# A change to a kernel

A Trainium2 kernel in raw Bass. Each change is traced through the code before it is run; then its result is given, and at the end why.

## The inputs

From the reference program:

~~~python
D_MODEL = 1024
BATCH = 1
SEQ = 256
DEPTH = 2
GRID_W = 64
CTX_LEN = 256
RWKV_HEADS = 8
RWKV_HEAD_DIM = 64
RWKV_WIDTH = RWKV_HEADS * RWKV_HEAD_DIM
DECAY_LORA = 64
AAA_LORA = 64
GATE_LORA = 128
N_DIR = 2
GN_EPS = 64e-5
MLA_HEADS = 8
QK_NOPE = 64
QK_ROPE = 32
QK_HEAD = QK_NOPE + QK_ROPE
V_HEAD = 64
MLA_WIDTH = MLA_HEADS * V_HEAD
Q_LORA = 384
KV_LORA = 128
ROPE_AXIS = QK_ROPE // 2
ROPE_THETA = 10000.0
Q_BLOCK = 128
FNO_GROUPS = 8
FNO_GROUP_DIM = 64
FNO_WIDTH = FNO_GROUPS * FNO_GROUP_DIM
N_BRANCH = 3
N_RWKV_IN = 3 * RWKV_WIDTH + N_DIR * DECAY_LORA + N_DIR * AAA_LORA + GATE_LORA
N_MLA_IN = Q_LORA + KV_LORA + QK_ROPE
N_IN = N_RWKV_IN + N_MLA_IN + FNO_WIDTH + N_BRANCH * D_MODEL
IN_SPLITS = (N_RWKV_IN, N_RWKV_IN + N_MLA_IN, N_RWKV_IN + N_MLA_IN + FNO_WIDTH)
FFN_HIDDEN = ((8 * D_MODEL + 3 * 256 - 1) // (3 * 256)) * 256
RMS_EPS = 1e-6
kernel_name = "hybrid_rwkv7_mla_fnet_dit_block"
~~~

The reference program's inputs, by name, type and shape:

~~~text
x: float32 [1, 256, 1024]
c: float32 [1, 1024]
ctx: float32 [1, 256, 1024]
c_ctx: float32 [1024]
w_mod: float32 [2, 1024, 6144]
b_mod: float32 [2, 6144]
g_norm1: float32 [2, 1024]
w_in: float32 [2, 1024, 6048]
mu_prev: float32 [2, 1920]
mu_next: float32 [2, 1920]
w0: float32 [2, 2, 512]
w2: float32 [2, 2, 64, 512]
a0: float32 [2, 2, 512]
a2: float32 [2, 2, 64, 512]
k_k: float32 [2, 512]
k_a: float32 [2, 512]
r_k: float32 [2, 8, 64]
g2: float32 [2, 128, 512]
gn_w: float32 [2, 512]
gn_b: float32 [2, 512]
w_rwkv_o: float32 [2, 512, 1024]
g_cq: float32 [2, 384]
g_ckv: float32 [2, 128]
w_uq: float32 [2, 384, 768]
w_ukv: float32 [2, 128, 1024]
g_qn: float32 [2, 96]
g_kn: float32 [2, 96]
w_mla_o: float32 [2, 512, 1024]
w_fno: float32 [2, 512, 1024]
w_out: float32 [2, 1024, 1024]
g_norm2: float32 [2, 1024]
w_ffn_in: float32 [2, 1024, 5632]
w_ffn_out: float32 [2, 2816, 1024]
~~~

## The kernel

This version passes the check below. Parts that the changes do not touch are left out, as marked.

~~~python
from contextlib import ExitStack
import concourse.bass as bass
import numpy as np
from concourse import mybir
FP32 = mybir.dt.float32
FP32R = mybir.dt.float32r
ACT = mybir.ActivationFunctionType
ALU = mybir.AluOpType
AX = mybir.AxisListType
P = 128
D = 1024
DT = D // P
SEQ = 256
CTX = 256
TOK = CTX + SEQ
# ... lines 16 to 18 left out
HD = 64
PAIRS = HEADS // 2
WIDTH = HEADS * HD
NDIR = 2
# ... lines 23 to 25 left out
QK_NOPE, QK_ROPE = 64, 32
QK = QK_NOPE + QK_ROPE
VH = 64
# ... lines 29 to 37 left out
RMS_EPS = 1e-6
GN_EPS = 64e-5
KAPPA = float(np.exp(-0.5))
# ... lines 41 to 46 stand in the diff
CHUNK_W = SLOT // 2
VEC_ROWS = [("g_norm1", 8), ("g_norm2", 8), ("mu_prev", 15), ("mu_next", 15), ("w0", 8), ("a0", 8),
            ("k_k", 4), ("k_a", 4), ("r_k", 4), ("gn_w", 4), ("gn_b", 4), ("g_cq", 3), ("g_ckv", 1)]
VEC_AT = {}
# ... lines 51 to 56 left out
def shape_constants():
    f = np.float32
    out = {}
    out["ident"] = np.eye(P, dtype=f)
    out["head_ones"] = np.kron(np.eye(2), np.ones((HD, HD))).astype(f)
    n = np.arange(HD)
    ang = 2 * np.pi * ((n[:, None] * n[None, :]) % HD) / HD
    pick = np.zeros((PAIRS, 2, HD, HEADS))
# ... lines 65 to 67 left out
    out["pick_heads"] = pick.transpose(1, 0, 2).reshape(P, PAIRS * HEADS).astype(f)
    out["spread_heads"] = pick.transpose(2, 0, 1).reshape(HEADS, PAIRS * P).astype(f)
    out["dft_feature"] = np.concatenate([np.kron(np.eye(2), np.cos(ang)), np.kron(np.eye(2), np.sin(ang))],
                                        axis=1).astype(f)
    t = np.arange(SEQ)
    ang = 2 * np.pi * ((t[:, None] * t[None, :]) % SEQ) / SEQ
    norm = 1.0 / np.sqrt(SEQ * HD)
    out["dft_token"] = np.concatenate([np.cos(ang) * norm, -np.sin(ang) * norm], axis=1).astype(f)
    inv = 10000.0 ** (-np.arange(0, ROPE_AXIS, 2, dtype=np.float64) / ROPE_AXIS)
    cos, sin = np.ones((QK, SEQ)), np.zeros((QK, SEQ))
    rot = np.zeros((QK, QK))
    h = ROPE_AXIS // 2
    for axis, pos in enumerate((t // GRID_W, t % GRID_W)):
        a = pos[None, :] * inv[:, None]
        lo = QK_NOPE + axis * ROPE_AXIS
        for part in (0, h):
            cos[lo + part:lo + part + h] = np.cos(a)
            sin[lo + part:lo + part + h] = np.sin(a)
        for i in range(h):
            rot[lo + h + i, lo + i] = -1.0
            rot[lo + i, lo + h + i] = 1.0
# ... lines 89 to 109 stand in the diff
    every = []
    def __init__(self, ctx, nc, name):
        self.sem = ctx.enter_context(nc.semaphore(name))
        self.base = 0
        self.made = 0
        Signal.every.append(self)
    def mark(self, ins):
        self.made += Signal.trips
        return ins.then_inc(self.sem, 1)
# ... lines 119 to 134 left out
def build_in(ctx, nc, ins, out):
    def sb(name, shape):
        return ctx.enter_context(nc.sbuf_tensor(name, shape, FP32))
    def sig(name):
        return Signal(ctx, nc, name)
    X = sb("X", [P, DT, TOK])
# ... lines 141 to 152 stand in the diff
    silu_c = sb("silu_c", [P, DT, 2])
    mod = sb("mod", [P, 6, DT, 2])
    scale_1 = sb("scale_1", [P, DT, 2])
    scale_2 = sb("scale_2", [P, DT, 2])
    mu_self = sb("mu_self", [P, Z_TILES])
    ka_rest = sb("ka_rest", [P, PAIRS])
    g_head = sb("g_head", [QK, 2])
    w2_sb = sb("w2_sb", [P, WIDTH])
    a2_sb = sb("a2_sb", [P, WIDTH])
    g2_sb = sb("g2_sb", [P, WIDTH])
    DEC = [sb(f"decay_{d}", [HD, HEADS]) for d in range(NDIR)]
    DEC_KEPT = [sb(f"decay_kept_{d}", [HD, HEADS]) for d in range(NDIR)]
    BANK = ctx.enter_context(nc.psum_tensor("BANK", [P, 8, 512], FP32))
    arena = (nc.sbuf_base + 63) // 64 * 64
    arena_n = (nc.sbuf_usable_end - arena) // 64 * 16
    def place(name, at, n, dtype=FP32):
        return nc.alloc_sbuf_tensor_at(name, [P, n], dtype, offset=arena + 4 * at)[:]
    def parts(name, at, tiles, n=TOK):
        return [place(f"{name}_{x}", at + i * tiles * n, tiles * n, FP32R).rearrange("p (k t) -> p k t", t=n)
                for i, x in enumerate(("high", "low"))]
# ... lines 173 to 178 left out
    HS = parts("H", H0, DT)
    WS2 = parts("W", W0, CHUNKS, CHUNK_W)
    def carve(mem, at, *shape):
# ... lines 182 to 184 left out
        flat = mem[:, at:at + n]
# ... lines 186 to 190 left out
    def v(name, i):
        at = VEC_AT[name][0] + i
        return vec[:, at:at + 1]
# ... lines 194 to 263 left out
        def high_ahead(self, act, before=None):
# ... lines 265 to 269 left out
        def low_ahead(self, dve, before=None):
# ... lines 271 to 322 left out
    class Modulation:
# ... lines 324 to 356 left out
        def take(self, act, a):
            act.wait_ge(*mod_used(DT * (a + 1)))
            mod_summed.mark(nc.scalar.activation(MOD_ROWS[:, self.supers[a]], BANK[:, self.banks[a]], ACT.Copy))
    def pad_condition(pool):
        padded.mark(nc.gpsimd.memset(silu_wide, 0.0))
    def widen_condition(act):
        act.wait_ge(*padded(1))
        wide_ready.mark(nc.scalar.activation(silu_wide[:, :, 0:2], silu_c[:], ACT.Copy))
    def finish_modulation(dve, session):
        steps = 0
        for a, g in enumerate(session.supers):
            at = slice(16 * g, 16 * (g + 1))
            dve.wait_ge(*mod_turned(a + 1))
            mod_kept.mark(nc.vector.tensor_tensor(flat_mod[:, at], session.sums(a).rearrange("p (m s) -> p m s", s=2),
                                                  bmod[:, at].unsqueeze(2).to_broadcast([P, 16, 2]), ALU.add))
            if g != 1:
                which, dst, name = (1, scale_1, "g_norm1") if g == 0 else (4, scale_2, "g_norm2")
                at = VEC_AT[name][0]
                dve.wait_ge(*mod_kept(a + 1))
                mod_step.mark(nc.vector.tensor_scalar(dst[:], mod[:, which], 1.0, None, ALU.add))
                steps += 1
                dve.wait_ge(*mod_step(steps))
                nc.vector.tensor_tensor(dst[:], dst[:], vec[:, at:at + DT].unsqueeze(2).to_broadcast([P, DT, 2]), ALU.mult)
    def load_vectors(pool, l):
        pool.dma_start(vec_rows[0:N_BMOD, 0, :], ins["b_mod"][l].rearrange("(k p) -> k p", p=P)).then_inc(rows_in, 16)
        for name, k in VEC_ROWS:
            at = VEC_AT[name][0]
# ... lines 384 to 386 left out
            pool.dma_start(vec_rows[at:at + k, 1, :], src.rearrange("(k p) -> k p", p=P)).then_inc(rows_in, 16)
# ... lines 388 to 398 left out
    def keep_vectors(dve, banks):
# ... lines 400 to 405 left out
        vec_kept.mark(nc.vector.tensor_tensor(mu_self[:], vec[:, mp:mp + Z_TILES], vec[:, mn:mn + Z_TILES], ALU.add))
        ka = VEC_AT["k_a"][0]
        nc.vector.tensor_scalar(ka_rest[:], vec[:, ka:ka + PAIRS], -1.0, 1.0, ALU.mult, ALU.add)
        dve.wait_ge(*vec_kept(3))
# ... lines 410 to 418 stand in the diff
            @block.sync
            def _(sp):
# ... lines 421 to 430 left out
                for dst, name in CONSTS:
# ... lines 432 to 441 left out
            def _(pe):
# ... lines 443 to 458 left out
                pe.wait_ge(consts_in, 16 * len(CONSTS))
# ... lines 460 to 476 left out
    def norm(scale, shift, t0, ahead, banks, save=False):
# ... lines 478 to 604 left out
    def features(session):
# ... lines 606 to 612 left out
        with stage() as block:
# ... lines 614 to 708 left out
            def _(dve):
                def scan_gates(d, j):
                    dve.wait_ge(*gate_ready(NDIR * j + d + 1))
                    scaled.mark(nc.vector.tensor_tensor_scan(INCL[d][:, j], chunk_start, EXCL[d][:, j], 0.0, ALU.mult, ALU.add))
# ... lines 713 to 733 left out
    HALF = PAIRS * HD
    free = [(r_flat, 0, SLOTS * SLOT), (WORK, Z_W * TOK, Z_G * TOK), (WORK, WORK_USED, WORK_N)]
    def scratch(*shape):
        n = 1
        for s in shape:
            n *= s
        for i, (mem, at, end) in enumerate(free):
            if at + n <= end:
                free[i] = (mem, at + n, end)
                return carve(mem, at, *shape)
        raise ValueError(f"no room for {shape}: {[(a, e) for _, a, e in free]}")
# ... lines 745 to 751 stand in the diff
    BK_TOK = [scratch(HEADS, HD) for _ in range(NDIR)]
    ARB = [scratch(HEADS, HD) for _ in range(NDIR)]
# ... lines 754 to 762 stand in the diff
    s_exp = sig("exps_ready")
    s_exp_used = [sig(f"exps_used_{i}") for i in range(2)]
    s_qr = [sig(f"qr_ready_{d}") for d in range(NDIR)]
    s_ops = [sig(f"operands_ready_{d}") for d in range(NDIR)]
    s_qr2 = [sig(f"qr_kept_{d}") for d in range(NDIR)]
    s_gram = [sig(f"gram_{d}") for d in range(NDIR)]
    s_lts = [sig(f"lt_kept_{d}") for d in range(NDIR)]
# ... lines 770 to 775 left out
    s_lm = [sig(f"level_mask_{d}") for d in range(NDIR)]
    s_x1 = [sig(f"x1_product_{d}") for d in range(NDIR)]
    s_x1_out = [sig(f"x1_out_{d}") for d in range(NDIR)]
    s_tx = [sig(f"merge_product_{d}") for d in range(NDIR)]
    s_t = [sig(f"inverse_merged_{d}") for d in range(NDIR)]
    s_w = [sig(f"w_product_{d}") for d in range(NDIR)]
    s_w_out = [sig(f"w_out_{d}") for d in range(NDIR)]
    s_sa_v = [sig(f"values_doubled_{d}") for d in range(NDIR)]
    s_sa = [sig(f"sa_product_{d}") for d in range(NDIR)]
    s_sa_out = [sig(f"sa_out_{d}") for d in range(NDIR)]
    s_y = [sig(f"y_product_{d}") for d in range(NDIR)]
    s_add = [sig(f"state_product_decayed_{d}") for d in range(NDIR)]
    s_ds = [sig(f"state_product_{d}") for d in range(NDIR)]
    s_y_out = [sig(f"y_added_{d}") for d in range(NDIR)]
    s_sd = [sig(f"state_decayed_{d}") for d in range(NDIR)]
    s_st = [sig(f"state_new_{d}") for d in range(NDIR)]
    s_init = sig("state_cleared")
# ... lines 793 to 800 stand in the diff
            for s in scan_signals:
                sp.sem_inc(s.sem, 1)
# ... lines 803 to 811 stand in the diff
    def scan(context_y):
        y0 = 0 if context_y else N
# ... lines 814 to 816 left out
        def run(eng, step):
            for first, end, need_y in ((0, N, context_y), (N, STEPS - 1, True)):
                Signal.trips = end - first
                with eng.Fori(first, end) as i:
                    step(i, need_y, True)
# ... lines 822 to 828 stand in the diff
        later_half = lambda d: first_half(1 - d)
        def of_head(h, half):
            return slice(h * HD + half.start, h * HD + half.stop)
        B_L, B_LT, B_G, B_S = 0, 1, 2, 3
# ... lines 833 to 838 stand in the diff
                def operands(i, t, d):
                    pool.wait_ge(*at_step(s_gram[d], i, 3))
# ... lines 841 to 843 left out
                    s_ops[d].mark(nc.gpsimd.tensor_tensor(BK[d][:, :, 1], KD[d][:, :, bass.ds(t, CHUNK)], EXPS[d][:, 2], ALU.mult))
                def step(i, need_y, more):
                    t = [tokens(pool, d, i + 1) for d in range(NDIR)] if more else None
                    for d in range(NDIR):
                        pool.wait_ge(*at_step(s_st[d], i))
                        pool.wait_ge(*at_step(s_exp, i, 2, d + 1))
                        hold(pool, "pool")
# ... lines 851 to 861 stand in the diff
                pool.wait_ge(*s_init(1))
                for d in range(NDIR):
# ... lines 864 to 867 left out
            def _(act):
                def exps(i, t, d):
# ... lines 870 to 873 left out
                    at = bass.ds(t, CHUNK)
                    e = EXPS[d]
                    excl = EXCL[0][:, :, at] if d == 0 else EXPO[:, 1]
                    incl = INCL[0][:, :, at] if d == 0 else EXPO[:, 0]
                    nc.scalar.activation(e[:, 0], excl, ACT.Exp, scale=-KAPPA)
                    nc.scalar.activation(e[:, 1], incl, ACT.Exp, scale=-KAPPA)
                    nc.scalar.activation(e[:, 2], incl, ACT.Exp, scale=KAPPA)
                    act.wait_ge(*at_step(s_sd[d], i))
                    for h, rows in enumerate((UP, DOWN)):
                        last = nc.scalar.activation(DEC[d][:].rearrange("p (j h) -> p j h", h=2)[:, :, h:h + 1],
                                                    INCL[d][rows, :, bass.ds(t + (CHUNK - 1), 1)], ACT.Exp, scale=-KAPPA)
                    s_exp.mark(last)
                def step(i, need_y, more):
                    here = [tokens(act, d, i) for d in range(NDIR)]
                    t = [tokens(act, d, i + 1) for d in range(NDIR)] if more else None
                    def bk_token_major(d):
                        act.wait_ge(*at_step(s_bk_turned[d], i, 1, 1))
                        act.wait_ge(*at_step(s_ds[d], i))
# ... lines 892 to 899 stand in the diff
                    bk_token_major(0)
# ... lines 901 to 908 stand in the diff
                            exps(i + 1, t[l // 2 - 1], l // 2 - 1)
                        if l in (1, 3):
                            d = (l - 1) // 2
                            act.wait_ge(*at_step(s_v_turned[d], i, 1, 1))
                            act.wait_ge(*at_step(s_ds[d], i))
                            s_v_tok[d].mark(nc.scalar.activation(STATE_V[d][DOWN].rearrange("p g t -> p (g t)"), BANK[DOWN, 4 * d + B_S], ACT.Copy))
                        if l >= 4:
                            d = l - 4
                            act.wait_ge(*at_step(s_v_tok[d], i, 1, 1))
                            s_sa_v[d].mark(nc.scalar.activation(SA_V[d][DOWN].rearrange("p g t -> p (g t)"), BANK[DOWN, 4 * d + B_S], ACT.Copy))
                    for d in range(NDIR):
                        act.wait_ge(*at_step(s_w[d], i, 1, 1))
                        s_w_out[d].mark(nc.scalar.activation(WS[d], pairs(4 * d + B_L, 0), ACT.Copy))
                    for d in range(NDIR):
                        act.wait_ge(*at_step(s_sa[d], i, 1, 1))
                        for h, rows in enumerate((UP, DOWN)):
                            last = nc.scalar.activation(by_head(SA_V[d][UP], h), pairs(4 * d + B_LT, 0)[rows], ACT.Copy, scale=-1.0)
                        s_sa_out[d].mark(last)
# ... lines 927 to 930 left out
            def _(dve):
                def exponents(i, t):
                    at = bass.ds(t, CHUNK)
                    whole = INCL[1][:, :, bass.ds(t + (CHUNK - 1), 1)].to_broadcast([P, PAIRS, CHUNK])
                    dve.wait_ge(*at_step(s_exp, i, 2))
                    hold(dve, "dve")
                    nc.vector.tensor_tensor(EXPO[:, 0], whole, EXCL[1][:, :, at], ALU.subtract)
                    s_expo.mark(nc.vector.tensor_tensor(EXPO[:, 1], whole, INCL[1][:, :, at], ALU.subtract))
                def operands(i, t, d):
                    at = bass.ds(t, CHUNK)
                    e = EXPS[d]
                    dve.wait_ge(*at_step(s_exp, i, 2, d + 1))
                    dve.wait_ge(*at_step(s_gram[d], i, 3))
                    dve.wait_ge(*at_step(s_bk_tok[d], i))
                    hold(dve, "dve")
                    nc.vector.tensor_tensor(BK[d][:, :, 0], BB[d][:, :, at], e[:, 2], ALU.mult)
                    nc.vector.tensor_tensor(QR[d][:, :, 0], KK[:, :, at], e[:, 0], ALU.mult)
                    s_qr[d].mark(nc.vector.tensor_tensor(QR[d][:, :, 1], Z[:, Z_R:Z_R + PAIRS, at], e[:, 1], ALU.mult))
                def keep(i, d):
                    dve.wait_ge(*at_step(s_ds[d], i))
                    dve.wait_ge(*at_step(s_qr[d], i, 1, 1))
                    for h, rows in enumerate((UP, DOWN)):
                        last = nc.vector.tensor_copy(by_head(QRG[d][UP], h), QR[d][rows])
                    s_qr2[d].mark(last)
                def step(i, need_y, more):
                    here = [tokens(dve, d, i) for d in range(NDIR)] if need_y else None
                    t = [tokens(dve, d, i + 1) for d in range(NDIR)] if more else None
                    def gram_out(d):
                        dve.wait_ge(*at_step(s_gram[d], i, 3, 3))
                        for h, rows in enumerate((UP, DOWN)):
# ... lines 961 to 994 stand in the diff
                            keep(i, l - 1)
                        if more and l == 3:
# ... lines 997 to 1000 left out
                    if need_y:
                        dve.wait_ge(*y_clear(1))
                        for d in range(NDIR):
                            at = bass.ds(here[d], CHUNK)
                            dve.wait_ge(*at_step(s_y[d], i - y0, 1, 1))
                            dve.wait_ge(*at_step(s_y_out[1 - d], i - y0, 1, d))
                            hold(dve, "dve")
                            s_y_out[d].mark(nc.vector.tensor_tensor(Y[:, :, at], Y[:, :, at], pairs(4 * d + B_G, 0), ALU.add))
                    for d in range(NDIR):
                        dve.wait_ge(*at_step(s_sd[d], i, 1, 1))
                        dve.wait_ge(*at_step(s_ds[d], i, 1, 1))
                        s_add[d].mark(nc.vector.tensor_tensor(STATE_V[d][UP], BANK[UP, 4 * d + B_S].rearrange("p (g t) -> p g t", g=HEADS),
# ... lines 1013 to 1018 stand in the diff
                for d in range(NDIR):
                    operands(0, chunk_of(d, 0), d)
                run(dve, step)
            @block.tensor
            def _(pe):
                def each(bank, at, width, lhs, rhs, stride=None):
                    stride = stride or width
                    for j in range(PAIRS):
                        for rows in (UP, DOWN):
                            last = nc.tensor.matmul(BANK[rows, bank, at + j * stride:at + j * stride + width],
                                                    lhs(j)[rows], rhs(j)[rows], start=True, stop=True)
# ... lines 1030 to 1052 stand in the diff
                        hold(pe)
                        s_gram[d].mark(each(bank + B_G, 0, 2 * HD, lambda j: BK[d][:, j, 1], qr))
                    for d in range(NDIR):
                        pe.wait_ge(*at_step(s_add[d], i))
                        hold(pe)
                        for j in range(PAIRS):
                            last = nc.tensor.transpose(BANK[:, 4 * d + B_S, j * P:(j + 1) * P], BK[d][:, j].rearrange("p q t -> p (q t)"), ident[:])
                        s_bk_turned[d].mark(last)
                    for l in range(1, LEVELS):
                        if l in (1, 3):
# ... lines 1063 to 1065 left out
                            hold(pe)
                            for j in range(PAIRS):
                                last = nc.tensor.transpose(BANK[:, 4 * d + B_S, j * P:(j + 1) * P], VF[d][:, j].rearrange("p q t -> p (q t)"), ident[:])
# ... lines 1069 to 1090 stand in the diff
                        pe.wait_ge(*at_step(s_v_tok[d], i, 1, 1))
                        pe.wait_ge(*at_step(s_st[d], i))
                        hold(pe)
                        for g, j, rows in heads():
                            last = nc.tensor.matmul(BANK[rows, 4 * d + B_L, j * HD:(j + 1) * HD], QRG[d][:, g, 0], STATE_V[d][:, g],
                                                    start=True, stop=True)
                        s_w[d].mark(last)
                    if need_y:
                        for d in range(NDIR):
                            for g, j, rows in heads():
                                nc.tensor.matmul(BANK[rows, 4 * d + B_G, j * HD:(j + 1) * HD], STATE_V[d][:, g], QRG[d][:, g, 1],
                                                 start=(j == 0), stop=False)
# ... lines 1103 to 1110 stand in the diff
                            hold(pe)
                            for g, j, rows in heads():
                                last = nc.tensor.matmul(BANK[rows, 4 * d + B_G, j * HD:(j + 1) * HD], SA_V[d][UP, g], ARB[d][UP, g],
                                                        start=False, stop=(j == PAIRS - 1))
                            s_y[d].mark(last)
                    for d in range(NDIR):
                        pe.wait_ge(*at_step(s_sa_out[d], i, 1, 1))
# ... lines 1118 to 1120 left out
                        for g, j, rows in heads():
                            last = nc.tensor.matmul(BANK[UP, 4 * d + B_S, g * HD:(g + 1) * HD], BK_TOK[d][:, g], SA_V[d][:, g],
                                                    start=True, stop=True)
                        s_ds[d].mark(last)
# ... lines 1125 to 1129 left out
    O_R = parts("o_rwkv", OR0, PAIRS)
    def rwkv_output(l, t0, ahead):
# ... lines 1132 to 1137 left out
        with stage() as block:
# ... lines 1139 to 1145 left out
            def _(pe):
                for j in range(PAIRS):
                    sums.mark(nc.tensor.matmul(BANK[:, j, 0:n], head_ones[:], Y[:, j, t0:], start=True, stop=True))
                for j in range(PAIRS):
                    pe.wait_ge(*scaled(j + 1))
                    product.mark(nc.tensor.matmul(BANK[:, 4 + j, 0:n], head_ones[:], A1[:, j, t0:], start=True, stop=True))
# ... lines 1152 to 1164 left out
            def _(act):
# ... lines 1166 to 1170 left out
                for j in range(PAIRS):
                    act.wait_ge(*gate_ready(j + 1))
                    high_ready.mark(nc.scalar.activation(O_R[0][:, j, t0:], A4[:, j, t0:], ACT.Copy))
            @block.vector
            def _(dve):
                c = 0
                for j in range(PAIRS):
                    dve_sig.mark(nc.vector.tensor_tensor(A1[:, j, t0:], KD[0][:, j, t0:], KD[1][:, j, t0:], ALU.add))
# ... lines 1179 to 1227 left out
    def mla_project(l, w, ahead):
        groups = (((3,), KV_LORA, "g_ckv"), ((2, 0, 1), Q_LORA, "g_cq"))
        sq = carve(WORK, 5 * TOK, 6, TOK)
        with stage() as block:
# ... lines 1232 to 1235 left out
            def _(pe):
# ... lines 1237 to 1242 left out
                for c, m in enumerate(MLA_ORDER):
                    wm = w.arrived(pe, c)
                    rows = P if m < 4 else QK_ROPE
# ... lines 1246 to 1253 left out
            def _(act):
# ... lines 1255 to 1259 left out
                for c, m in enumerate(MLA_ORDER):
                    rows = P if m < 4 else QK_ROPE
# ... lines 1262 to 1270 left out
            def _(dve):
                def scale(g):
# ... lines 1273 to 1289 left out
    Q_SCALE = carve(WORK, M1 + 4 * TOK + 256, 2, HEADS, 4)
    def mla_heads(l, tq, loads):
# ... lines 1292 to 1304 left out
        with stage() as block:
# ... lines 1306 to 1373 left out
            def _(act):
# ... lines 1375 to 1378 left out
                for u in range(U):
                    h = u % HEADS
                    t = tq if is_q(u) else 0
                    rows = slice(0, QK if is_q(u) else QK_NOPE)
# ... lines 1383 to 1444 left out
    def attention(tq, ahead):
# ... lines 1446 to 1452 left out
        with stage() as block:
# ... lines 1454 to 1457 left out
            def _(pe):
                for u in range(-2, U + 2):
# ... lines 1460 to 1465 left out
                    if u >= 2:
                        h, q = units[u - 2]
                        rows = slice((h % 2) * VH, (h % 2 + 1) * VH)
# ... lines 1469 to 1484 left out
            def _(dve):
                c = 0
                for u in range(-1, U + 2):
# ... lines 1488 to 1500 left out
                    if u >= 2:
                        h, q = units[u - 2]
                        rows = slice((h % 2) * VH, (h % 2 + 1) * VH)
# ... lines 1504 to 1509 left out
            def _(act):
                for u in range(U + 1):
                    if u < U:
# ... lines 1513 to 1516 left out
                        squares.mark(nc.scalar.activation(PR(u)[:, 0:keys(u)], BANK[:, SCORES[u % 4], 0:keys(u)], ACT.Exp, bias=stat[:, 1, u:u + 1],
                                                          scale=Q_SCALE[:, 0, h, q:q + 1], accum_out=stat[:, 2, 2 * u:2 * u + 1]))
# ... lines 1519 to 1798 left out
    HALF_CHUNKS = FT // 2
    def ffn_out_weights(l):
# ... lines 1801 to 1806 left out
        def used(c):
            x, at = divmod(c, HALF_CHUNKS)
            return product(4 * (x + 1)) if at == HALF_CHUNKS - 1 else slot_used(c + 1 - x)
        return Chunks(sources, chunks, used)
    def ffn_out(l, t0, w, session, ahead):
# ... lines 1812 to 1818 left out
        with stage() as block:
# ... lines 1820 to 1843 left out
            def _(pe):
                for c in range(2 * HALF_CHUNKS):
                    x, at = divmod(c, HALF_CHUNKS)
# ... lines 1847 to 1960 left out
~~~

## The check

Each version is built for the chip and then run in the instruction-level simulator with its race detector on. The run must end, and the outputs must be finite and agree with the reference within bounds. A version can fail by a data race, a semaphore race, a deadlock, NaN or inf, wrong values, a read of memory that it has not written, or a refusal by the build. The simulator fills memory that was never written with NaN and refuses most reads of bytes that still belong to an earlier tile.

## Change 1, to the kernel above

~~~diff
--- before.py
+++ after.py
@@ -41,6 +41,7 @@
 CHUNK = 64
 SEG_CHUNKS = SEQ // CHUNK
 LEVELS = 6
+BLOCK = 32
 SLOTS = 3
 SLOT = 2048
 CHUNKS = 3
@@ -89,21 +90,22 @@
     out["rope"] = np.concatenate([cos, sin, rot], axis=1).astype(f)
     r, c = np.arange(HD)[:, None], np.arange(HD)[None, :]
     stack = lambda m: np.concatenate([m, m], axis=0)
-    masks = []
+    masks, block_masks = [], []
     for d in range(NDIR):
         earlier = (lambda a, b: a < b) if d == 0 else (lambda a, b: a > b)
         level = []
-        for l in range(LEVELS):
+        for l in range(LEVELS - 1):
             b = 1 << l
             same = (r // (2 * b) == c // (2 * b)) & (r // b != c // b)
             level.append(same & earlier(r, c))
         strict_t = earlier(r, c)
         incl_t = strict_t | (r == c)
         parts = [-(level[0].T.astype(f)), -(level[0].astype(f))] + [m.astype(f) for m in level[1:]]
-        parts += [strict_t.astype(f), incl_t.astype(f)]
-        masks.append(np.concatenate([stack(m) for m in parts], axis=1))
+        block_masks += [np.concatenate([m[0:BLOCK, 0:BLOCK]] * (P // BLOCK), axis=0) for m in parts]
+        masks += [stack(strict_t.astype(f)), stack(incl_t.astype(f))]
     out["masks"] = np.concatenate(masks, axis=1).astype(f)
-    out["eye_heads"] = stack(np.eye(HD)).astype(f)
+    out["block_masks"] = np.concatenate(block_masks, axis=1).astype(f)
+    out["eye_blocks"] = np.concatenate([np.eye(BLOCK)] * (P // BLOCK), axis=0).astype(f)
     return out
 class Signal:
     trips = 1
@@ -141,12 +143,13 @@
     ident = sb("ident", [P, P])
     ones = sb("ones", [P, P])
     head_ones = sb("head_ones", [P, P])
-    eye_heads = sb("eye_heads", [P, HD])
+    eye_blocks = sb("eye_blocks", [P, BLOCK])
     pick_heads = sb("pick_heads", [P, PAIRS, HEADS])
     spread_heads = sb("spread_heads", [HEADS, PAIRS, P])
     rope = sb("rope", [QK, 2 * SEQ + QK])
     pick = sb("pick", [QK, 4 * HEADS])
-    masks = sb("masks", [P, NDIR, LEVELS + 3, HD])
+    masks = sb("masks", [P, NDIR, 2, HD])
+    block_masks = sb("block_masks", [P, NDIR, LEVELS, BLOCK])
     vec_rows = sb("vec_rows", [P, 2, P])
     vec = sb("vec", [P, N_VEC])
     bmod = sb("bmod", [P, N_BMOD])
@@ -410,9 +413,10 @@
         nc.vector.tensor_scalar(mu_self[:], mu_self[:], -1.0, 1.0, ALU.mult, ALU.add)
     tokens = carve(WORK, 0, 4, D)
     c_rows = carve(WORK, 4 * D, P)[0:2 * DT]
-    CONSTS = ((head_ones[:], "head_ones"), (eye_heads[:], "eye_heads"), (rope[:], "rope"),
+    CONSTS = ((head_ones[:], "head_ones"), (eye_blocks[:], "eye_blocks"), (rope[:], "rope"),
               (pick_heads[:].rearrange("p j g -> p (j g)"), "pick_heads"), (spread_heads[:].rearrange("g j p -> g (j p)"), "spread_heads"),
-              (masks[:].rearrange("p d m n -> p (d m n)"), "masks"))
+              (masks[:].rearrange("p d m n -> p (d m n)"), "masks"),
+              (block_masks[:].rearrange("p d m n -> p (d m n)"), "block_masks"))
     X_BANKS = (0, 1, 3, 7)
     def opening(session, ahead):
         with stage() as block:
@@ -745,7 +749,7 @@
     QR = [scratch(PAIRS, 2, HD) for _ in range(NDIR)]
     BK = [scratch(PAIRS, 2, HD) for _ in range(NDIR)]
     VF = [scratch(PAIRS, 2, HD) for _ in range(NDIR)]
-    T2 = [scratch(2, PAIRS, HD) for _ in range(NDIR)]
+    T2 = [scratch(3, PAIRS, BLOCK) for _ in range(NDIR)]
     QRG = [scratch(HEADS, 2, HD) for _ in range(NDIR)]
     STATE_V = [scratch(HEADS, HD) for _ in range(NDIR)]
     SA_V = [scratch(HEADS, HD) for _ in range(NDIR)]
@@ -754,9 +758,9 @@
     SD = [scratch(HEADS, HD) for _ in range(NDIR)]
     EXPO = scratch(2, PAIRS, HD)
     EXPS = [scratch(3, PAIRS, HD) for _ in range(NDIR)]
-    LTS = [scratch(PAIRS, HD) for _ in range(NDIR)]
-    LM = [scratch(PAIRS, HD) for _ in range(NDIR)]
-    X1 = [scratch(PAIRS, HD) for _ in range(NDIR)]
+    LTS = [scratch(2, PAIRS, BLOCK) for _ in range(NDIR)]
+    LM = [scratch(PAIRS, BLOCK) for _ in range(NDIR)]
+    X1 = [scratch(PAIRS, BLOCK) for _ in range(NDIR)]
     WS = [scratch(PAIRS, HD) for _ in range(NDIR)]
     UP, DOWN = slice(0, HD), slice(HD, P)
     s_expo = sig("exponents_ready")
@@ -793,8 +797,9 @@
     y_clear = sig("y_cleared")
     s_first = [sig(f"first_level_{d}") for d in range(NDIR)]
     s_arb = [sig(f"arb_kept_{d}") for d in range(NDIR)]
+    s_later = [sig(f"later_block_kept_{d}") for d in range(NDIR)]
     scan_signals = [s_expo, s_exp, s_init, *s_qr, *s_ops, *s_qr2, *s_gram, *s_lts, *s_gram_out, *s_bk_tok, *s_bk_turned, *s_v_turned, *s_add, *s_v, *s_v_tok, *s_sa_v, *s_lm, *s_x1, *s_x1_out,
-                    *s_tx, *s_t, *s_w, *s_w_out, *s_sa, *s_sa_out, *s_y, *s_ds, *s_y_out, *s_sd, *s_st, *s_first, *s_arb]
+                    *s_tx, *s_t, *s_w, *s_w_out, *s_sa, *s_sa_out, *s_y, *s_ds, *s_y_out, *s_sd, *s_st, *s_first, *s_arb, *s_later]
     with stage() as block:
         @block.sync
         def _(sp):
@@ -803,9 +808,10 @@
                 s.made += 1
     Signal.end_stage()
     NL = LEVELS - 1
+    NM = NL - 1
     N = SEG_CHUNKS
     def lanes(mask):
-        return mask.unsqueeze(1).to_broadcast([P, PAIRS, HD])
+        return mask.unsqueeze(1).to_broadcast([P, PAIRS, BLOCK])
     STEPS = 2 * N
     def chunk_of(d, i):
         return CHUNK * i if d == 0 else (CHUNK * (N - 1) + (TOK - CHUNK) * i) % TOK
@@ -822,7 +828,7 @@
                 Signal.trips = 1
             step(STEPS - 1, True, False)
         def level_mask(d, l):
-            return masks[:, d, 1 + l]
+            return block_masks[:, d, 1 + l]
         def at_step(s, i, k=1, n=0):
             return s.sem, s.base + k * i + n
         first_half = lambda d: slice(HD // 2 * d, HD // 2 * (d + 1))
@@ -833,6 +839,9 @@
         by_head = lambda tile, h: (tile.rearrange("p (j h) t -> p j h t", h=2)[:, :, h] if len(tile.shape) == 3 else
                                    tile.rearrange("p (j h) q t -> p j h q t", h=2)[:, :, h])
         pairs = lambda bank, a: BANK[:, bank, a:a + HALF].rearrange("p (j t) -> p j t", j=PAIRS)
+        BLOCKS = PAIRS * BLOCK
+        blocks = lambda bank, a: BANK[:, bank, a:a + BLOCKS].rearrange("p (j t) -> p j t", j=PAIRS)
+        near = lambda d: HALF + BLOCKS * d
         with stage() as block:
             @block.gpsimd
             def _(pool):
@@ -851,11 +860,11 @@
                         nc.gpsimd.tensor_copy(DEC_KEPT[d][:], DEC[d][:])
                         s_sd[d].mark(nc.gpsimd.tensor_tensor(SD[d][UP], STATE_V[d][UP], DEC[d][:].unsqueeze(2).to_broadcast([HD, HEADS, HD]), ALU.mult))
                     for l in range(1, LEVELS):
-                        for d in range(NDIR):
+                        for d in range(NDIR if l < NL else 0):
                             if l == 1:
                                 pool.wait_ge(*at_step(s_lts[d], i, 1, 1))
                             pool.wait_ge(*at_step(s_x1[d], i, NL, l - 1))
-                            s_lm[d].mark(nc.gpsimd.tensor_tensor(LM[d], LTS[d], lanes(level_mask(d, l)), ALU.mult))
+                            s_lm[d].mark(nc.gpsimd.tensor_tensor(LM[d], LTS[d][:, d], lanes(level_mask(d, l)), ALU.mult))
                         if more and l in (3, 5):
                             d = (l - 3) // 2
                             operands(i + 1, t[d], d)
@@ -892,8 +901,9 @@
                         s_bk_tok[d].mark(nc.scalar.activation(BK_TOK[d].rearrange("p g t -> p (g t)"), BANK[:, 4 * d + B_S], ACT.Copy))
                     for d in range(NDIR):
                         act.wait_ge(*at_step(s_gram[d], i, 3, 1))
-                        act.wait_ge(*at_step(s_lm[d], i, NL))
-                        s_lts[d].mark(nc.scalar.activation(LTS[d], BANK[:, 4 * d + B_LT].rearrange("p (j q t) -> p j q t", j=PAIRS, q=2)[:, :, 0], ACT.Copy))
+                        act.wait_ge(*at_step(s_lm[d], i, NM))
+                        act.wait_ge(*at_step(s_x1[d], i, NL))
+                        s_lts[d].mark(nc.scalar.activation(LTS[d].rearrange("p q j t -> p (q j t)"), BANK[:, 4 * d + B_LT, HALF:2 * HALF], ACT.Copy))
                         act.wait_ge(*at_step(s_v_tok[d], i))
                         v_here = Z[:, Z_V:Z_V + PAIRS, bass.ds(here[d], CHUNK)]
                         s_v[d].mark(nc.scalar.activation(VF[d], v_here.unsqueeze(2).to_broadcast([P, PAIRS, 2, HD]), ACT.Copy))
@@ -901,8 +911,14 @@
                     for l in range(1, LEVELS):
                         for d in range(NDIR):
                             act.wait_ge(*at_step(s_x1[d], i, NL, l))
-                            cols = slice(0, HD) if l < NL else first_half(d)
-                            s_x1_out[d].mark(nc.scalar.activation(X1[d][:, :, cols], pairs(4 * d + B_L, 0)[:, :, cols], ACT.Copy))
+                            s_x1_out[d].mark(nc.scalar.activation(X1[d], blocks(4 * d + B_L, 0), ACT.Copy, scale=1.0 if l < NL else -1.0))
+                        for d in range(NDIR if l == NL else 0):
+                            act.wait_ge(*at_step(s_t[d], i, LEVELS, NL))
+                            act.wait_ge(*at_step(s_sa[d], i))
+                            for h in range(2):
+                                rows = of_head(h, later_half(d))
+                                last = nc.scalar.activation(T2[d][rows, 2], T2[d][rows, 1], ACT.Copy)
+                            s_later[d].mark(last)
                         if l == 1:
                             bk_token_major(1)
                         if more and l in (2, 4):
@@ -961,34 +977,33 @@
                             last = nc.vector.tensor_tensor(
                                 by_head(QRG[d][DOWN], h).rearrange("p j q t -> p j (q t)"),
                                 BANK[rows, 4 * d + B_G].rearrange("p (j n) -> p j n", j=PAIRS),
-                                masks[rows, d, LEVELS + 1:LEVELS + 3].rearrange("p q t -> p (q t)").unsqueeze(1).to_broadcast([HD, PAIRS, 2 * HD]),
+                                masks[rows, d].rearrange("p q t -> p (q t)").unsqueeze(1).to_broadcast([HD, PAIRS, 2 * HD]),
                                 ALU.mult)
                         s_gram_out[d].mark(last)
                     for d in range(NDIR):
-                        both = BANK[:, 4 * d + B_L:4 * d + B_LT + 1].rearrange("p b (j n) -> p b j n", j=PAIRS)[:, :, :, 0:HD]
+                        both = BANK[:, 4 * d + B_L:4 * d + B_LT + 1, near(d):near(d) + BLOCKS].rearrange("p b (j n) -> p b j n", j=PAIRS)
+                        start = T2[d][:, 0:2]
                         dve.wait_ge(*at_step(s_lts[d], i, 1, 1))
                         dve.wait_ge(*at_step(s_gram[d], i, 3, 2))
-                        s_first[d].mark(nc.vector.tensor_tensor(T2[d], both, masks[:, d, 0:2].unsqueeze(2).to_broadcast([P, 2, PAIRS, HD]), ALU.mult))
+                        s_first[d].mark(nc.vector.tensor_tensor(start, both, block_masks[:, d, 0:2].unsqueeze(2).to_broadcast([P, 2, PAIRS, BLOCK]), ALU.mult))
                         dve.wait_ge(*at_step(s_first[d], i, 1, 1))
-                        s_t[d].mark(nc.vector.tensor_tensor(T2[d].rearrange("p q j t -> p (q j) t"), T2[d].rearrange("p q j t -> p (q j) t"),
-                                                            eye_heads[:].unsqueeze(1).to_broadcast([P, 2 * PAIRS, HD]), ALU.add))
-                        lt = BANK[:, 4 * d + B_LT].rearrange("p (j q t) -> p j q t", j=PAIRS, q=2)
+                        s_t[d].mark(nc.vector.tensor_tensor(start.rearrange("p q j t -> p (q j) t"), start.rearrange("p q j t -> p (q j) t"),
+                                                            eye_blocks[:].unsqueeze(1).to_broadcast([P, 2 * PAIRS, BLOCK]), ALU.add))
                         for h, rows in enumerate((UP, DOWN)):
-                            last = nc.vector.tensor_tensor(by_head(ARB[d][UP], h), lt[rows, :, 1],
-                                                           masks[rows, d, LEVELS + 2].unsqueeze(1).to_broadcast([HD, PAIRS, HD]), ALU.mult)
+                            last = nc.vector.tensor_tensor(by_head(ARB[d][UP], h), pairs(4 * d + B_LT, 0)[rows],
+                                                           masks[rows, d, 1].unsqueeze(1).to_broadcast([HD, PAIRS, HD]), ALU.mult)
                         s_arb[d].mark(last)
                     for l in range(1, LEVELS):
                         for d in range(NDIR):
                             dve.wait_ge(*at_step(s_tx[d], i, NL, l))
                             dve.wait_ge(*at_step(s_t[d], i, LEVELS, l))
                             if l < LEVELS - 1:
-                                s_t[d].mark(nc.vector.tensor_tensor(T2[d].rearrange("p q j t -> p (q j t)"), T2[d].rearrange("p q j t -> p (q j t)"),
-                                                                    BANK[:, 4 * d + B_LT], ALU.subtract))
+                                both = T2[d][:, 0:2].rearrange("p q j t -> p (q j t)")
+                                s_t[d].mark(nc.vector.tensor_tensor(both, both, BANK[:, 4 * d + B_LT, 0:HALF], ALU.subtract))
                             else:
                                 for h in range(2):
-                                    rows, cols = of_head(h, first_half(d)), later_half(d)
-                                    last = nc.vector.tensor_tensor(T2[d][rows, 1, :, cols], T2[d][rows, 1, :, cols],
-                                                                   pairs(4 * d + B_LT, HALF)[rows, :, cols], ALU.subtract)
+                                    rows = of_head(h, first_half(d))
+                                    last = nc.vector.tensor_copy(T2[d][rows, 2], blocks(4 * d + B_LT, BLOCKS)[rows])
                                 s_t[d].mark(last)
                         if l <= NDIR:
                             gram_out(l - 1)
@@ -1013,6 +1028,8 @@
                                                               DEC_KEPT[d][:].unsqueeze(2).to_broadcast([HD, HEADS, HD]), ALU.mult))
                         dve.wait_ge(*at_step(s_add[d], i, 1, 1))
                         s_st[d].mark(nc.vector.tensor_tensor(STATE_V[d][UP], STATE_V[d][UP], SD[d][UP], ALU.add))
+                for d in range(NDIR):
+                    nc.vector.memset(BANK[:, 4 * d + B_LT, HALF:2 * HALF], 0.0)
                 nc.vector.memset(STATE_V[0][UP], 0.0)
                 s_init.mark(nc.vector.memset(STATE_V[1][UP], 0.0))
                 exponents(0, chunk_of(1, 0))
@@ -1030,23 +1047,43 @@
                     return last
                 def heads():
                     return [(2 * j + h, j, rows) for j in range(PAIRS) for h, rows in enumerate((UP, DOWN))]
-                def halves(bank, at, out_rows, out_cols, lhs, rhs, k_rows):
+                def each_block(bank, at, lhs, rhs):
+                    for j in range(PAIRS):
+                        for b in range(P // BLOCK):
+                            rows = slice(b * BLOCK, (b + 1) * BLOCK)
+                            last = nc.tensor.matmul(BANK[rows, bank, at + j * BLOCK:at + (j + 1) * BLOCK], lhs[rows, j], rhs[rows, j],
+                                                    start=True, stop=True)
+                    return last
+                def across(bank, at, out_rows, lhs, rhs, k_rows):
                     for j in range(PAIRS):
                         for h in range(2):
                             k = of_head(h, k_rows)
-                            last = nc.tensor.matmul(BANK[of_head(h, out_rows), bank, at + j * HD + out_cols.start:at + j * HD + out_cols.stop],
-                                                    lhs[k, j, out_rows], rhs[k, j, out_cols], start=True, stop=True)
+                            last = nc.tensor.matmul(BANK[of_head(h, out_rows), bank, at + j * BLOCK:at + (j + 1) * BLOCK], lhs[k, j], rhs[k, j],
+                                                    start=True, stop=True)
+                    return last
+                def gram_blocks(bank, at, lhs, rhs, wide=None):
+                    for j in range(PAIRS):
+                        for half in (slice(0, BLOCK), slice(BLOCK, HD)):
+                            for h, rows in enumerate((UP, DOWN)):
+                                if half == wide:
+                                    out = BANK[of_head(h, half), bank, HALF:2 * HALF].rearrange("p (b j t) -> p b j t", b=2, j=PAIRS)[:, :, j]
+                                    cols = slice(0, HD)
+                                else:
+                                    out, cols = BANK[of_head(h, half), bank, at + j * BLOCK:at + (j + 1) * BLOCK], half
+                                last = nc.tensor.matmul(out, lhs(j)[rows, half], rhs(j)[rows, cols], start=True, stop=True)
                     return last
                 def step(i, need_y, more):
                     for d in range(NDIR):
                         bank = 4 * d
                         q = lambda j: QR[d][:, j, 0]
+                        b = lambda j: BK[d][:, j, 0]
                         qr = lambda j: QR[d][:, j].rearrange("p q t -> p (q t)")
                         pe.wait_ge(*at_step(s_qr[d], i, 1, 1))
                         pe.wait_ge(*at_step(s_sa_out[d], i))
                         hold(pe)
-                        s_gram[d].mark(each(bank + B_LT, 0, 2 * HD, lambda j: BK[d][:, j, 0], qr))
-                        s_gram[d].mark(each(bank + B_L, 0, HD, q, lambda j: BK[d][:, j, 0], 2 * HD))
+                        gram_blocks(bank + B_LT, near(d), b, q, wide=first_half(d))
+                        s_gram[d].mark(each(bank + B_LT, 0, HD, b, lambda j: QR[d][:, j, 1]))
+                        s_gram[d].mark(gram_blocks(bank + B_L, near(d), q, b))
                         pe.wait_ge(*at_step(s_ops[d], i, 1, 1))
                         if need_y:
                             pe.wait_ge(*at_step(s_y_out[d], i - y0))
@@ -1069,22 +1106,23 @@
                             s_v_turned[d].mark(last)
                         for d in range(NDIR):
                             pe.wait_ge(*at_step(s_t[d], i, LEVELS, l))
-                            pe.wait_ge(*at_step(s_lm[d], i, NL, l))
+                            if l < NL:
+                                pe.wait_ge(*at_step(s_lm[d], i, NM, l))
                             hold(pe)
                             if l < NL:
-                                s_x1[d].mark(each(4 * d + B_L, 0, HD, lambda j: LM[d][:, j], lambda j: T2[d][:, 0, j]))
+                                s_x1[d].mark(each_block(4 * d + B_L, 0, LM[d], T2[d][:, 0]))
                             else:
-                                s_x1[d].mark(halves(4 * d + B_L, 0, later_half(d), first_half(d), LM[d], T2[d][:, 0], first_half(d)))
+                                s_x1[d].mark(across(4 * d + B_L, 0, later_half(d), LTS[d][:, 1 - d], T2[d][:, 0], first_half(d)))
                         for d in range(NDIR):
                             pe.wait_ge(*at_step(s_x1_out[d], i, NL, l))
                             if l == 1:
                                 pe.wait_ge(*at_step(s_arb[d], i, 1, 1))
                             hold(pe)
                             if l < NL:
-                                each(4 * d + B_LT, 0, HD, lambda j: T2[d][:, 1, j], lambda j: X1[d][:, j])
-                                s_tx[d].mark(each(4 * d + B_LT, HALF, HD, lambda j: X1[d][:, j], lambda j: T2[d][:, 1, j]))
+                                each_block(4 * d + B_LT, 0, T2[d][:, 1], X1[d])
+                                s_tx[d].mark(each_block(4 * d + B_LT, BLOCKS, X1[d], T2[d][:, 1]))
                             else:
-                                s_tx[d].mark(halves(4 * d + B_LT, HALF, first_half(d), later_half(d), X1[d], T2[d][:, 1], later_half(d)))
+                                s_tx[d].mark(across(4 * d + B_LT, BLOCKS, first_half(d), X1[d], T2[d][:, 1], later_half(d)))
                     for d in range(NDIR):
                         pe.wait_ge(*at_step(s_gram_out[d], i, 1, 1))
                         pe.wait_ge(*at_step(s_qr2[d], i, 1, 1))
@@ -1103,8 +1141,16 @@
                     for d in range(NDIR):
                         pe.wait_ge(*at_step(s_w_out[d], i, 1, 1))
                         pe.wait_ge(*at_step(s_t[d], i, LEVELS, LEVELS))
+                        pe.wait_ge(*at_step(s_later[d], i, 1, 1))
                         hold(pe)
-                        s_sa[d].mark(each(4 * d + B_LT, 0, HD, lambda j: T2[d][:, 1, j], lambda j: WS[d][:, j]))
+                        for j in range(PAIRS):
+                            for h, rows in enumerate((UP, DOWN)):
+                                one = of_head(h, first_half(d))
+                                out = slice(j * HD, (j + 1) * HD)
+                                nc.tensor.matmul(BANK[one, 4 * d + B_LT, out], T2[d][one, 1, j], WS[d][one, j], start=True, stop=True)
+                                last = nc.tensor.matmul(BANK[of_head(h, later_half(d)), 4 * d + B_LT, out], T2[d][rows, 2, j], WS[d][rows, j],
+                                                        start=True, stop=True)
+                        s_sa[d].mark(last)
                     if need_y:
                         for d in range(NDIR):
                             pe.wait_ge(*at_step(s_sa_out[d], i, 1, 1))
~~~

### Trace

1. Hunks in order.
 - Constants: `BLOCK = 32`; `masks` keeps strict and inclusive only; `block_masks` and `eye_blocks` are new.
 - SBUF tensors and `CONSTS` follow.
 - Scratch: T2 (3, PAIRS, 32), LTS (2, PAIRS, 32), LM and X1 (PAIRS, 32).
 - New semaphore `s_later`, new `NM`, `near`, `blocks`.
 - Pool builds LM for levels 1–4 only.
 - ACT: LTS copy, X1 copy, copies into T2 slot 2.
 - DVE: start, ARB, merges, last-level copy, memsets of bank B_LT columns 256:512.
 - PE: `each_block`, `across`, `gram_blocks`, a two-part `s_sa` product.

2. Masks. The level loop is now `range(LEVELS - 1)`: b = 1..16. `parts` has two level-0 masks and levels 1–4, six entries, matching `[P, NDIR, LEVELS, BLOCK]`. `level_mask` returns `block_masks[:, d, 1 + l]`, indices 2..5 for l = 1..4. With 2b at most 32, the upper-left 32×32 cut repeats in every block. `masks[rows, d]` is (strict, inclusive) for gram_out, and `masks[rows, d, 1]` is inclusive for ARB. Each new constant is in `CONSTS`, and the printed wait is `16 * len(CONSTS)`. Masks go from 1152 to 256+384 words per partition and the scratch tiles do not grow.

3. Where does the gram land? HALF = 256, BLOCKS = 128, `near(0)` = 256, `near(1)` = 384. For d=0, `wide` is slice(0,32): rows 0:32 of each head receive both column blocks, at 256+32j and 384+32j. Rows 32:64 receive columns 32:64 at 256+32j. So slot 0 is the diagonal everywhere, and slot 1 is L21 transposed on the first rows. For d=1, `wide` is slice(32,64): the diagonal is in slot 1 for both halves, the far block in slot 0. That agrees with `LTS[d][:, d]` and `LTS[d][:, 1 - d]`. The wide output [32, 2, 32] has 64 elements against 64 moving columns, with partitions from dim 0 only.

4. Does ACT read unwritten PSUM? It copies all of 256:512, and the far slot of the later rows has no gram writer. DVE's `nc.vector.memset(BANK[:, 4 * d + B_LT, HALF:2 * HALF], 0.0)` fills both banks first. Nothing else printed in the scan writes 256:512 there: ARB and sa use 0:256, merges 0:256. Starting matmuls clear bits over the bank; the Trainium skill's PSUM page says only bits are cleared, not data, and that the data remains readable. The zeros stay finite. PE's first gram waits on `s_qr[d]`, marked by DVE operands queued behind both memsets; the VectorE queue is strict FIFO, so neither bank is written during the memset.

5. Gram counts. `s_gram` is marked after the ARB product, after the B_L blocks, and after B_G: three per step. The first mark follows `gram_blocks` into B_LT on PE, where matmuls complete in program order, so the ACT wait at 3i+1 covers both. DVE waits for `s_lts` and then 3i+2 before reading B_L and B_LT, so ACT has left B_LT. PE is then at most in B_G, another bank.

6. Start and merges. `both` is [P, 2, 4, 32], as are `start` and the broadcast mask. B_L with `-level0.T` gives T, B_LT with `-level0` gives its transpose, and the identity is added. At l=1, LM transposed times T gives L·T; T·X1 goes to columns 0:128 and X1ᵀ·Tᵀ to 128:256. DVE subtracts columns 0:256 in (q, j, t) order, which matches. PE's l=1 write into B_LT waits for `s_arb`, so the ARB read has ended.

7. Level semaphores. `s_lm`: four marks per step, waited as `NM`, l by PE for l<5, and by ACT as 4i before LTS is rewritten. `s_x1`: five marks; ACT's added wait at 5i protects LTS from the level-5 PE read of the previous step. `s_t`: one start, four merges, one copy, six = LEVELS. At step 0 the waits at 0 are satisfied at once; at i=4, LM at l=2 needs 18 marks, made as 16+2. At the last step, i=7, PE needs `s_t` 48, made by 42+6.

8. Level 5. PE reads `LTS[d][:, 1 - d]` without an `s_lm` wait. Is LTS ordered? `s_t` at 6i+5 follows `s_first`, which follows DVE's wait on `s_lts`; the chain closes it. The product is L21·T1 on later rows. ACT copies with scale -1.0; first rows of X1 hold negated level-4 data, written and unused. The second product is (-L21·T1)ᵀ·T2ᵀ = T21ᵀ on first rows, columns 128:256, exactly what DVE copies to slot 2. Old contents need no subtraction, since the off-diagonal starts empty.

9. Slot 2. DVE writes first rows, ACT later rows: disjoint partitions. ACT waits for `s_t` 6i+5, the final diagonal, and `s_sa` at i, the last reader. DVE waits for `s_tx` 5i+5, queued on PE behind the previous sa. PE waits for `s_t` 6i+6 and `s_later` i+1, so all 128 partitions are written. The next start over slot 1 waits for the next `s_lts`, queued on ACT behind this copy, and for gram marks behind sa. ACT's waits at l=5 need PE's level-5 x1, which needs only `s_t` 6i+5: no cycle.

10. The sa product. First rows: K=32, T1ᵀ with W1. Later rows: K=64, stacked T21ᵀ and T2ᵀ with the whole of W. Result T21·W1 + T2·W2, right for d=1 as well with halves swapped. Output fills columns 0:256 of B_LT, as `pairs(4 * d + B_LT, 0)` reads.

11. PE tiles. The skill's PSUM page warns that two row tiles of one tiling mode writing one bank × quadrant at the same time collide. `each_block` writes quadrant b from row tile b. `across` changes the pairing, but the prior writer of that quadrant is drained through `s_t`. In sa, each quadrant has one row range. Gram quadrants take UP or DOWN consistently, behind `s_sa_out`. W into B_L comes after PE's own level-5 wait on `s_x1_out`. Starts are multiples of 32; `halves` already used 96.

12. Reset and space. `s_later` is in `scan_signals`, so its first increment matches the others. The total semaphore count depends on lines left out; two are added.

13. No fault is found in the printed lines. The riskiest new access is ACT's read of the far slot that no matmul writes; the DVE memset ahead of `s_qr` closes it. The forecast is a pass, the residual risk being builder rules on the wide output and semaphore count.

Verdict before the run: it passes the check (chance of passing: 84 in 100).

### Result

The version passed the check.

## Why change 1 passed

A near version read memory that it had not written, or went out of bounds:

~~~text
RuntimeError: Attempt to read data for psum tensor BANK (id: 1) accessed memory that's partially uninitialized
~~~

From that version to this one:

~~~diff
--- before.py
+++ after.py
@@ -1029,4 +1029,6 @@
                         dve.wait_ge(*at_step(s_add[d], i, 1, 1))
                         s_st[d].mark(nc.vector.tensor_tensor(STATE_V[d][UP], STATE_V[d][UP], SD[d][UP], ALU.add))
+                for d in range(NDIR):
+                    nc.vector.memset(BANK[:, 4 * d + B_LT, HALF:2 * HALF], 0.0)
                 nc.vector.memset(STATE_V[0][UP], 0.0)
                 s_init.mark(nc.vector.memset(STATE_V[1][UP], 0.0))
~~~

The riskiest access is ACT's copy into `LTS[d]` from `BANK[:, 4 * d + B_LT, HALF:2 * HALF]`, all 128 partitions.

`gram_blocks` writes two 32-column blocks per pair only where `half == wide`. The later rows of each head get one block, so 128 of the 256 columns have no gram writer there: 384:512 for d=0, 256:384 for d=1. The printed merges, ARB and sa products use 0:256.

The added `nc.vector.memset(BANK[:, 4 * d + B_LT, HALF:2 * HALF], 0.0)` writes those bytes. It precedes `operands` on DVE, and PE's first gram waits for `s_qr[d]`.

The near version lacks only this loop and stops with "psum tensor BANK ... partially uninitialized". The message names no instruction; the ACT copy is likely the reader. The deciding rule, that a copy must not read unwritten PSUM bytes, comes from the message.

Later steps run starting matmuls on this bank without another memset. The Trainium skill's PSUM page says such a matmul clears bits, not data.

The zeros feed no product: `LM` takes slot `d`, and `across` takes slot `1 - d` only on `first_half(d)` rows. What the near version would do on a chip is not run.

The trace in hindsight. Step 4 decided it: it found the far slot without a gram writer and quoted the memset.

Step 5 has one false statement, "PE is then at most in B_G, another bank". After B_G, PE can go on to the other direction's gram and to the transposes into `B_S`. Its next write to B_L of the same d waits for `s_t`, and to B_LT for `s_x1_out` and, at l=1, `s_arb`, so the conclusion stands.

The counts recompute: 18 = 16+2, 48 = 42+6, 1152 against 256+384 words.

Step 2 leans on the left-out body of the loop over `CONSTS`, and step 12 leaves the semaphore total open. The pass settles the builder doubts about the wide output and the two added semaphores.

To carry over. When a copy is widened to a whole PSUM range while the matmuls fill it only for some partitions, list the writer of each partition block and column range, and check that an ordered write fills the rest before the first read, even if those values are never used.
